# A change to a kernel

A Trainium2 kernel in raw Bass. Each change is traced through the code before it is run; then its result is given, and at the end why.

## The inputs

From the reference program:

~~~python
D_MODEL = 1024
BATCH = 1
SEQ = 256
DEPTH = 1
D_MIX = D_MODEL
D_CONV = D_MIX // 2
CONV_GROUPS = 8
D_GLA = D_MIX - D_CONV
GLA_HEADS = 4
HEAD_V = D_GLA // GLA_HEADS
HEAD_K = HEAD_V // 2
D_GLA_K = GLA_HEADS * HEAD_K
GATE_RANK = 16
GATE_NORMALIZER = 16.0
CHUNK = 64
D_FF = 2816
CONV_WIDTH = 3
EPS = 1e-6
SPLIT_SIZES = (D_CONV, D_CONV, D_CONV,
               D_GLA_K, D_GLA_K, D_GLA, D_GLA,
               GATE_RANK, GATE_RANK)
D_IN = sum(SPLIT_SIZES)
DEPTH_2 = 2
HEAD_DIM = 64
N_HEADS_TOTAL = D_MODEL // HEAD_DIM
N_HEADS_FOX = N_HEADS_TOTAL // 2
N_HEADS_SB = N_HEADS_TOTAL - N_HEADS_FOX
N_HEADS_SWA = N_HEADS_TOTAL
N_KV_SWA = max(1, N_HEADS_SWA // 8)
WINDOW = 128
Q_BLOCK = 128
ROPE_THETA = 500000.0
ROPE_DIM = HEAD_DIM // 4
D_FF_2 = ((8 * D_MODEL // 3 + 127) // 128) * 128
N_EXPERTS = 8
TOP_K = 2
D_FF_EXPERT = 7 * D_MODEL // 2
D_PLE = 256
LN_EPS = 1e-5
N_EVEN = (DEPTH_2 + 1) // 2
N_ODD = DEPTH_2 // 2
DEEPNORM_ALPHA = (2.0 * DEPTH_2) ** 0.25
def setup_inputs(seed=0):
    out = dict(first_inputs(seed))
    for name, value in second_inputs(seed + 1).items():
        if name != "x":
            out[name + "_2"] = value
    return out
def setup_inputs(seed=0):
    import zlib
    import numpy as np
    out = dict(_drawn_inputs(seed))
    spreads = {}
    factors = {'gate_bias_fwd': 3.655, 'gate_bias_bwd': 3.135, 'c_sinks_2': 7.821, 'router_b_2': 6.476}
    for name, (base, spread) in spreads.items():
        noise = np.random.default_rng([zlib.crc32(name.encode()), seed]).standard_normal(out[name].shape)
        drawn = base * np.exp(spread * noise) if base else spread * noise
        out[name] = jnp.asarray(drawn.astype(out[name].dtype))
    for name, factor in factors.items():
        out[name] = (out[name] * factor).astype(out[name].dtype)
    return out
~~~

## The kernel

This version passes the check below. Parts that the changes do not touch are left out, as marked.

~~~python
from contextlib import ExitStack
import concourse.bass as bass
from concourse import mybir
ALU = mybir.AluOpType
ACT = mybir.ActivationFunctionType
F32 = mybir.dt.float32
F32R = mybir.dt.float32r
I32 = mybir.dt.int32
BF16 = mybir.dt.bfloat16
U32 = mybir.dt.uint32
AX_X = mybir.AxisListType.X
P = 128
SEQ, D = 256, 1024
NT = SEQ // P
KD = D // P
NB = 512
RING = 4
CHUNK = 2048
D_HALF = 512
# ... lines 20 to 27 stand in the diff
RMS_EPS, LN_EPS = 1e-6, 1e-5
DH = 64
N_AB = 8
# ... lines 31 to 47 left out
N_STREAM = ["w_in", "w_out", "w_up", "w_down", "ab_in", "ab_out", "ffn_up", "ffn_down", "ple0", "qkv", "c_out",
            "moe", "ple1"]
def weight_plan(w):
# ... lines 51 to 53 left out
    def project(m, k, n):
        return [wide(m, k, n0, min(NB, n - n0)) for n0 in range(0, n, NB)]
# ... lines 56 to 77 left out
def build(nc, a, out, upto="end"):
    weights = dict(
        w_in=a["w_in"][0], w_out=a["w_out"][0], w_up=a["w_up"][0], w_down=a["w_down"][0],
# ... lines 81 to 89 left out
    phase, chunk0 = {}, {}
    c = b = 0
    for name, blocks in plan:
        phase[name], chunk0[name] = [], c
# ... lines 94 to 98 left out
    LOOPS = {"w_up": (5, NB), "ffn_up": (5, NB)}
    with ExitStack() as ctx:
# ... lines 101 to 114 left out
        def layout(first, *specs):
            made = []
            for name, shape, dt in specs:
                made.append(at(name, shape, dt, first))
                first += nbytes(shape)
            return made
        sems = {}
        def S(name):
            if name not in sems:
                sems[name] = ctx.enter_context(nc.semaphore(name))
            return sems[name]
# ... lines 126 to 128 left out
        x = sb("x", [P, NT, D])
        at_y = free[0]
        y = sb("y", [P, NT, D])
        gain = sb("gain", [P, 2, D])
        ident = sb("ident", [P, P])
# ... lines 134 to 147 left out
        route_u = sb("route_u", [P, NT, 8], U32)
        route_i = sb("route_i", [P, 4], I32)
        at_xt = free[0]
# ... lines 151 to 160 stand in the diff
        (kout, st, lrt) = layout(
            o_logd, ("kout", [P, NT, NB], F32),
            ("st", [P, 2, 2, 2 * NT, P], F32),
            ("lrt", [2 * RANK + 1, SEQ], F32))
        (state,) = layout(o_logd + 5 * nbytes([P, 4, SEQ]), ("state", [P, 4, 4, HEAD_V], F32))
        (ht_hi, ht_lo, ug, uv, cw, cw_rows) = layout(
            at_phase, ("ht_hi", [P, KF, SEQ], F32R), ("ht_lo", [P, KF, SEQ], F32R), ("ug", [P, 4, SEQ], F32),
            ("uv", [P, 4, SEQ], F32), ("cw", [P, 3, 2 * KF], F32), ("cw_rows", [2 * KF, 3, P], F32))
        (ks_t, qs_t, ka_t, qa_t, vs, va, s_all, stick, pt, mask_fox, mask_sb, keep_sb, neg_head, lf, fbias, cq, smx) = layout(
# ... lines 170 to 175 left out
        gate_hi, gate_lo = (layout(at_y + t * nbytes([P, D]), (f"gate_{n}", [N_AB, SCW], F32R))[0] for t, n in enumerate(("hi", "lo")))
        (s_first,) = layout(at_xt, ("s_first", [P, N_AB, SCW], F32))
        (p2, qk2, pt2, mask_swa, kdup, rope, rtmp, smx2, sink, s_more) = layout(
# ... lines 179 to 182 left out
        (pn, ppt_hi, ppt_lo) = layout(
            TOP - 3 * nbytes([P, NT, D_PLE]), ("pn", [P, NT, D_PLE], F32), ("ppt_hi", [P, 2, SEQ], F32R),
            ("ppt_lo", [P, 2, SEQ], F32R))
        (busy_first,) = layout(at_phase, ("busy_first", [P, NB], BF16))
        (sig, p_out) = layout(at_phase, ("sig", [P, 2, NT, NB], F32), ("p_out", [P, NT, D], F32))
        (xn_hi, xn_lo, xg_hi, xg_lo, mh_hi, mh_lo, mg, mh, rw, rw_hi, rw_lo) = layout(
            at_phase, ("xn_hi", [P, NT, D], F32R), ("xn_lo", [P, NT, D], F32R), ("xg_hi", [P, KD, P], F32R),
# ... lines 190 to 192 left out
        (ys_hi, ys_lo, sel, selt, gslot) = layout(
            at_xt, ("ys_hi", [P, D], F32R), ("ys_lo", [P, D], F32R), ("sel", [P, NT, P], F32R),
# ... lines 195 to 198 left out
        scr = psum[:, 4:8, :]
# ... lines 200 to 206 left out
        def acc_tall(s, nc_):
            return psum[:, 2 * s:2 * s + -(-nc_ // 2), :].rearrange("p b (f n) -> p (b f) n", n=SEQ)
# ... lines 209 to 216 left out
        def split_loop(eng, name, body, me=None, unroll=False):
            bl = phase[name]
            if name in LOOPS and not unroll:
                trips, _ = LOOPS[name]
# ... lines 221 to 234 left out
        def wait_used(eng, c, r=0):
            eng.wait_ge(S("w_used"), RING + c + RING * r)
        def wait_evacuated(eng, bb, r=0):
            eng.wait_ge(S(f"acc_free{bb % 2}"), bb // 2 + 2 + r)
# ... lines 239 to 245 left out
        def _(sp):
# ... lines 247 to 292 left out
        def kv_place(g, c_):
            order = [[(0, 0), (1, 0), (0, 2), (1, 2), (2, 2), (3, 2)], [(0, 1), (1, 1), (2, 3), (3, 3), (2, 1), (3, 1)]]
            i = order[c_ % 2].index((g, c_))
            return scr[:, 2 * (c_ % 2) + i // 4, (i % 4) * P:(i % 4 + 1) * P]
        gains = [("norm_mix_pre", 0), ("norm_mix_post", 0), ("norm_ffn_pre", 0), ("norm_ffn_post", 0),
# ... lines 298 to 300 left out
        def _(pool):
            def one(ins):
                pool.drain()
            def gain_row(i):
                if i >= 2:
                    pool.wait_ge(S("gain_used"), i - 1)
                g, l = gains[i]
                pool.dma_start(gain[:, i % 2, :], a[g][l:l + 1, :].broadcast_to([P, D]))\
                    .then_inc(S(f"gain_landed{i % 2}"), 16)
# ... lines 310 to 323 stand in the diff
            pool.memset(q_half[:], 0.0).then_inc(S("q_half_zero"), 1)
            for t, v in ((ones, 1.0), (tri_incl, 1.0), (tri_excl, 1.0), (neg_from, -1.0), (neg_ones, -1.0),
                         (tri_fwd, DECAY), (tri_bwd, DECAY)):
# ... lines 327 to 329 left out
            one(None)
            for src, r, cc in (("gate_up_fwd", 0, 0), ("gate_up_bwd", RANK, N_GK)):
                pool.dma_start(gate_w[r:r + RANK, cc:cc + N_GK], a[src][0]).then_inc(S("gate_w_landed"), 16)
            for src, cc in (("gate_bias_fwd", 0), ("gate_bias_bwd", N_GK)):
                pool.dma_start(gate_w[2 * RANK:2 * RANK + 1, cc:cc + N_GK], a[src]).then_inc(S("gate_w_landed"), 16)
            keep(tri_incl[:], [[1, P]], 0, -1)
            keep(tri_excl[:], [[1, P]], -1, -1)
            keep(neg_from[:], [[-1, P]], 0, 1)
            keep(tri_fwd[:], [[1, P]], 0, -1)
            keep(tri_bwd[:], [[-1, P]], 0, 1)
# ... lines 340 to 366 stand in the diff
                pool.dma_start(pn[:], a["p_2"][0, 0].rearrange("(t p) n -> p t n", p=P)).then_inc(S("p_landed"), 16)
            gain_row(2)
            if "w_up" in live:
                gain_row(3)
            if "ab_in" in live:
                for i in (4, 5):
                    gain_row(i)
# ... lines 374 to 378 left out
                one(None)
# ... lines 380 to 388 left out
            if "ffn_up" in live:
                for i in (6, 7):
                    gain_row(i)
            if "qkv" in live:
                pool.wait_ge(S("p_t"), 1)
                pool.dma_start(pn[:], a["p_2"][1, 0].rearrange("(t p) n -> p t n", p=P)).then_inc(S("p_landed"), 16)
                for i in (8, 9):
                    gain_row(i)
                pool.wait_ge(S("ple_x"), 1)
                pool.dma_start(rope[:], a["rope"].rearrange("c (t p) n -> p c t n", p=P)).then_inc(S("rope_landed"), 16)
                pool.dma_start(sink[:], a["c_sinks_2"].broadcast_to([P, N_SWA])).then_inc(S("sink_landed"), 16)
                one(pool.memset(mask_swa[:], 0.0))
# ... lines 401 to 404 left out
            if "moe" in live:
                pool.wait_ge(S("at_y"), 2)
                pool.dma_start(rw[:], a["router_w_2"][0].rearrange("(k p) e -> p k e", p=P)).then_inc(S("rw_landed"), 16)
                for i in (10, 11):
                    gain_row(i)
        @block.scalar
        def _(act):
            me = Place()
            for s in range(2):
                act.sem_inc(S(f"acc_free{s}"), 1)
            def copy(o, i, func=ACT.Copy, **kw):
                return act.activation(o, i, func, **kw)
# ... lines 417 to 420 left out
            def round_to(c, r=0):
                while me.chunk < (c if me.looping else min(c, me.cap)):
                    round_chunk(me.chunk, r, CHUNK if me.looping else width[me.chunk])
                    me.chunk += 1
# ... lines 425 to 434 stand in the diff
            def evacuate(name, dst):
                def body(blocks, r):
                    for bb, cc, n0, n, ps in blocks:
                        round_to(cc + len(ps) + 2, r)
                        wait_used(act, cc + len(ps), r)
                        for t in range(NT):
                            i = copy(dst[:, t, sl(ncol(name, n0, r), n)], acc[bb % 2][t][:, 0:n])
                        i.then_inc(S(f"acc_free{bb % 2}"), 1)
                split_loop(act, name, body, me)
            def log_sigmoid_tail(o, z):
                copy(o, z, ACT.Abs)
                act.drain()
                copy(o, o, ACT.Exp, scale=-1.0)
                act.drain()
                return copy(o, o, ACT.Ln, bias=1.0)
            def squares(name):
                for bb, cc, n0, n, ps in phase[name]:
# ... lines 452 to 460 left out
                    copy(junk[:, t, :], x[:, t, :], ACT.Square, accum_out=stat[:, 6 + t:7 + t])
                    act.drain().then_inc(S("sq_ready"), 1)
# ... lines 463 to 475 stand in the diff
            root(0)
            round_to(1)
            for j in range(2):
                turned(0, j)
            round_to(2)
# ... lines 481 to 495 stand in the diff
            copy(e2[:], cum[:], ACT.Exp, scale=-1.0).then_inc(S("gla_exp"), 1)
# ... lines 497 to 520 stand in the diff
            copy(e2[:], scr[:, :, 0:SEQ], ACT.Square).then_inc(S("o_sq"), 1)
            act.wait_ge(S("o_ms"), 1)
            copy(ss8[:, 1, :], ss8[:, 0, :], ACT.Sqrt).then_inc(S("o_root"), 1)
            act.drain()
            copy(stat[:, 12:13], stat[:, 12:13], ACT.Silu)
            act.wait_ge(S("tile0_done"), 1)
            copy(p0[:, 0, O_GO:O_GO + D_HALF], acc[go_b[0] % 2][0], ACT.Silu).then_inc(S("go_ready"), 1)
# ... lines 528 to 534 stand in the diff
                (bg, cg, n0, n, _), (bv, cv, _, _, _) = blocks
                j, nc_ = n0 // NB, n // P
                end = cv + (cv - cg)
                def middle_tap(h, u, bb):
                    for k in range(nc_):
                        ch = h * KF + 4 * j + k
                        i = copy(u[:, k, :], acc_t(bb % 2, k), scale=cw[:, 1, ch:ch + 1])
# ... lines 542 to 557 left out
            if "w_up" in live:
                squares_x(lambda t: act.wait_ge(S("x_tile"), t + 1))
                root(2)
                operand(2)
# ... lines 562 to 574 left out
            def turned_block(block_, dst, scale=1.0):
                bb, cc, _, _, ps = block_
                wait_used(act, cc + len(ps))
                copy(dst[:], acc_tall(bb % 2, 4), scale=scale).then_inc(S(f"acc_free{bb % 2}"), 1)
            def value_block(block_, dst):
                bb, cc, _, _, ps = block_
# ... lines 581 to 583 left out
                i.then_inc(S(f"acc_free{bb % 2}"), 1)
# ... lines 585 to 639 left out
            def up_gated(blocks, r):
# ... lines 641 to 646 left out
                copy(ug[:, 0:nc_, :], acc_tall(bg % 2, nc_), ACT.Silu).then_inc(S(f"acc_free{bg % 2}"), 1)
# ... lines 648 to 660 left out
            def ple(i, m, r=0):
                blocks = phase[f"ple{i}"]
                round_to(blocks[0][1] + RING, r)
                for bb, cc, n0, n, ps in blocks[0:2]:
# ... lines 665 to 667 left out
                    j.then_inc(S(f"acc_free{bb % 2}"), 1)
                operand(m)
                for q, (bb, cc, n0, n, ps) in enumerate(blocks[2:4]):
# ... lines 671 to 674 left out
                    act.drain().then_inc(S(f"acc_free{bb % 2}"), 1)
# ... lines 676 to 732 left out
            if "moe" in live:
                act.wait_ge(S("rw_landed"), 16)
                copy(rw_hi[:], rw[:]).then_inc(S("rw_hi_ready"), 1)
                operand(9)
# ... lines 737 to 756 left out
        def _(dve):
            me = Place()
            dve.sem_inc(S("lo_ready"), RING)
            TT, STT, TS = dve.tensor_tensor, dve.scalar_tensor_tensor, dve.tensor_scalar
            def split_chunk(k, r, n):
                dve.wait_ge(S("hi_ready"), k + 1 + RING * r)
                TT(w_lo[:, k % RING, 0:n], w_raw[:, k % RING, 0:n], w_hi[:, k % RING, 0:n].bitcast(F32), ALU.subtract)\
                    .then_inc(S("lo_ready"), 1)
            def round_to(c, r=0):
# ... lines 766 to 781 stand in the diff
                dve.wait_ge(S("root_ready"), n + 1)
                dve.reciprocal(stat[:, 4:6], stat[:, 2:4])
                dve.drain()
            def rms_root(n):
                TS(stat[:, 0:2], stat[:, 6:8], 1.0 / D, RMS_EPS, ALU.mult, ALU.add)
                inverse_root(n)
            def rms_before(n, i):
                dve.wait_ge(S("sq_ready"), 2 * (n + 1))
                rms_root(n)
                g = row(i)
                for t in range(NT):
                    STT(y[:, t, :], x[:, t, :], stat[:, 4 + t:5 + t], g, ALU.mult, ALU.mult)
                    dve.drain().then_inc(S("t_source"), 1)
                dve.sem_inc(S("gain_used"), 1)
            def rms_after(n, i, name, done):
                dve.wait_ge(S("sq_ready"), 2 * (n + 1))
                TT(stat[:, 6:8], stat[:, 8:10], stat[:, 10:12], ALU.add)
                dve.drain()
                rms_root(n)
                g = row(i)
                for t in range(NT):
                    for bb, _, n0, w_, _ in phase[name]:
                        k = STT(y[:, t, n0:n0 + w_], acc[bb % 2][t], stat[:, 4 + t:5 + t], g[:, n0:n0 + w_], ALU.mult, ALU.mult)
                        if t == NT - 1:
                            k.then_inc(S(f"acc_free{bb % 2}"), 1)
                    dve.drain()
                    TT(x[:, t, :], x[:, t, :], y[:, t, :], ALU.add)
                    dve.drain().then_inc(S(done), 1)
                dve.sem_inc(S("gain_used"), 1)
            def add_half(h, part):
                cols = slice(h * NB, (h + 1) * NB)
                for t in range(NT):
                    k = STT(x[:, t, cols], x[:, t, cols], ALPHA, part(t), ALU.mult, ALU.add)
# ... lines 815 to 817 left out
            def follow_add(name):
                for bb, cc, n0, n, ps in phase[name]:
# ... lines 820 to 822 left out
                    dve.sem_inc(S(f"acc_free{bb % 2}"), 1)
            def layer_norm(n, i, src=x):
# ... lines 825 to 828 left out
                TS(stat[:, 0:2], stat[:, 9:12:2], LN_EPS, None, ALU.add)
                inverse_root(n)
                g, b_ = row(i), row(i + 1)
                for t in range(NT):
                    STT(x[:, t, :], src[:, t, :], stat[:, 8 + 2 * t:9 + 2 * t], g, ALU.subtract, ALU.mult)
                    dve.drain()
                    STT(x[:, t, :], x[:, t, :], stat[:, 4 + t:5 + t], b_, ALU.mult, ALU.add)
                    dve.drain().then_inc(S("t_source"), 1)
                dve.sem_inc(S("gain_used"), 2)
            def follow(name):
                def body(blocks, r):
                    for bb, cc, n0, n, ps in blocks:
# ... lines 841 to 847 stand in the diff
            dve.wait_ge(S("sq_ready"), 2)
            rms_root(0)
            for t in range(NT):
                TS(y[:, t, :], y[:, t, :], stat[:, 4 + t:5 + t], None, ALU.mult)
                dve.drain().then_inc(S("t_source"), 1)
            dve.sem_inc(S("gain_used"), 1)
            round_to(1)
            for j in range(2):
                turned(0, j)
# ... lines 857 to 863 stand in the diff
            dve.wait_ge(S("cum_t"), 1)
            cum_ps = scr[:, 0:2, :].rearrange("p b (f n) -> p (b f) n", n=SEQ)
            dve.tensor_copy(cum[:], cum_ps)
            dve.drain().then_inc(S("cum_ready"), 1)
            chunks = lambda t: t.rearrange("p f (c n) -> p f c n", n=GLA_CHUNK)
            for d, last in ((0, GLA_CHUNK - 1), (1, 0)):
                for f in (2 * d, 2 * d + 1):
                    v = chunks(cum[:])[:, f, :, :]
                    i = TT(chunks(e3[:])[:, f, :, :], v[:, :, last:last + 1].broadcast_to([P, 4, GLA_CHUNK]), v, ALU.subtract)
# ... lines 873 to 875 left out
            for d, last in ((0, GLA_CHUNK - 1), (1, 0)):
                dve.tensor_copy(dec[:, 2 * d:2 * d + 2, :], chunks(e1[:])[:, 2 * d:2 * d + 2, :, last])
            dve.drain()
            dve.wait_ge(S("qk0_ready"), 1)
            for n, (e, q) in enumerate(((e1, 0), (e2, 2), (e3, 2))):
                dve.wait_ge(S("gla_exp"), n + 1)
                for d in range(2):
# ... lines 883 to 888 stand in the diff
                dve.wait_ge(S("gla_scores"), d + 1)
                dve.copy_predicated(st[:, d].rearrange("p a b n -> p (a b) n"),
                                    tri[:].bitcast(I32).unsqueeze(1).broadcast_to([P, 8, P]),
# ... lines 892 to 897 stand in the diff
                for g in range(4):
                    src, dst = (step, step + 1) if g < 2 else (3 - step, 2 - step)
                    kv = kv_place(g, src)
                    if step == 0:
                        dve.tensor_copy(state[:, g, dst, :], kv)
                    else:
                        STT(state[:, g, dst, :], state[:, g, src, :], dec[:, g, src:src + 1], kv, ALU.mult, ALU.add)
# ... lines 905 to 910 stand in the diff
            e2h, o8 = (v[:].rearrange("p a (b n) -> p (a b) n", n=HEAD_V) for v in (e2, e3))
            dve.reduce_sum(ss8[:, 2, :], e2h, AX_X)
            dve.drain()
            TS(ss8[:, 0, :], ss8[:, 2, :], 1.0 / HEAD_V, RMS_EPS, ALU.mult, ALU.add).then_inc(S("o_ms"), 1)
            dve.wait_ge(S("o_root"), 1)
            dve.reciprocal(ss8[:, 2, :], ss8[:, 1, :])
            dve.drain()
            heads = lambda v: v.rearrange("p (b a n) -> p a b n", a=2, n=HEAD_V)
            for t in range(NT):
                TT(o8[:, 4 * t:4 * t + 4, :].rearrange("p (a b) n -> p a b n", b=2),
                   scr[:, 2 * t:2 * t + 2, 0:SEQ].rearrange("p a (b n) -> p a b n", n=HEAD_V),
                   ss8[:, 2, 4 * t:4 * t + 4].rearrange("p (a b) -> p a b", b=2).unsqueeze(3).broadcast_to([P, 2, 2, HEAD_V]),
                   ALU.mult)
# ... lines 924 to 936 stand in the diff
                (bg, cg, n0, n, _), (bv, cv, _, _, _) = blocks
                j, nc_ = n0 // NB, n // P
                def outer_taps(h, u, bb):
                    dve.wait_ge(S("tap_mid"), 2 * j + h + 1)
                    for tap in (0, 2):
                        o, s = (slice(1, SEQ), slice(0, SEQ - 1)) if tap == 0 else (slice(0, SEQ - 1), slice(1, SEQ))
                        for k in range(nc_):
                            ch = h * KF + 4 * j + k
                            STT(u[:, k, o], acc_t(bb % 2, k)[:, s], cw[:, tap, ch:ch + 1], u[:, k, o], ALU.mult, ALU.add)
                        dve.drain()
                    dve.sem_inc(S(f"acc_free{bb % 2}"), 1)
                round_to(cv + 2)
                outer_taps(0, ug, bg)
                dve.sem_inc(S("gate_conv"), 1)
# ... lines 951 to 953 left out
                TT(uv[:, 0:nc_, :], ug[:, 0:nc_, :], uv[:, 0:nc_, :], ALU.mult)
                dve.drain().then_inc(S("h_ready"), 1)
                split_h(j, j, nc_)
            def split_h(q, j, nc_):
                dve.wait_ge(S("ht_hi_ready"), q + 1)
                o = (slice(None), slice(4 * j, 4 * j + nc_))
                TT(ht_lo[o], uv[:, 0:nc_, :], ht_hi[o].bitcast(F32), ALU.subtract).then_inc(S("ht_ready"), 1)
            if "w_up" in live:
# ... lines 962 to 964 left out
                operand(2)
                split_loop(dve, "w_up", up_conv, me, unroll=True)
            if "w_down" in live:
                follow("w_down")
                rms_after(3, 3, "w_down", "t_source")
            def masked_scores(q, s_, smx_, mask):
                for h in range(8):
                    dve.wait_ge(S("at_qk"), 8 * q + h + 1)
                    TT(s_[:, h, :], scr[:, h % 4, 0:SCW], mask[:], ALU.add).then_inc(S("at_s"), 1)
# ... lines 974 to 1029 left out
            if "ab_in" in live:
# ... lines 1031 to 1040 left out
                TS(lf[0:N_AB, 0, :], acc[fa_b[0] % 2][0][0:N_AB, 0:SEQ], fbias[0:N_AB, 0:1], None, ALU.add)\
                    .then_inc(S(f"acc_free{fa_b[0] % 2}"), 1)
# ... lines 1043 to 1055 left out
                c_ = lf[0:N_AB, 3, :]
# ... lines 1057 to 1082 left out
                for t in range(NT):
# ... lines 1084 to 1086 left out
                    dve.drain().then_inc(S("t_source"), 1)
# ... lines 1088 to 1092 left out
            def up_gated(blocks, r):
# ... lines 1094 to 1099 left out
                TT(uv[:, 0:nc_, :], ug[:, 0:nc_, :], acc_tall(bv % 2, nc_), ALU.mult).then_inc(S(f"acc_free{bv % 2}"), 1)
# ... lines 1101 to 1125 left out
            if "ple0" in live:
                ple(0, 6)
                dve.sem_inc(S("ple_x"), 1)
            if "qkv" in live:
                dve.sem_inc(S("t_source"), NT)
# ... lines 1131 to 1155 left out
                dve.sem_inc(S("t_source"), NT)
# ... lines 1157 to 1174 left out
            def item(i):
                c0, r = N_BEFORE_MOE, i * R_ITEM
                for j in range(MOE_PAIRS):
# ... lines 1178 to 1184 left out
                    TT(mh[:, j % 2, :], mg[:], psum[:, 2 * (j % 2) + 1, :], ALU.mult).then_inc(S("mh_ready"), 1)
# ... lines 1186 to 1206 left out
            def lo_h(i, j):
                dve.wait_ge(S("mh_hi_ready"), MOE_PAIRS * i + j + 1)
                TT(mh_lo[:, 4 * j:4 * j + 4, :], psum[:, 6 + j % 2, :].rearrange("p (k n) -> p k n", n=P),
                   mh_hi[:, 4 * j:4 * j + 4, :].bitcast(F32), ALU.subtract).then_inc(S("mh_split"), 1)
# ... lines 1211 to 1219 left out
            if "moe" in live:
                dve.wait_ge(S("rw_hi_ready"), 1)
                TT(rw_lo[:], rw[:], rw_hi[:].bitcast(F32), ALU.subtract).then_inc(S("rw_split"), 1)
# ... lines 1223 to 1227 left out
                dve.sem_inc(S("y_added"), 2)
# ... lines 1229 to 1274 left out
                TS(route_i[:, 3:4], eidf[:, 3:4], float(N_EXP), None, ALU.add).then_inc(S("counted"), 1)
# ... lines 1276 to 1312 left out
        def _(pe):
            pe.sem_inc(S("w_used"), RING)
            mm = pe.matmul
            def rows_chunk(bl, i, hi, lo, rc=0, between=None, tiles=(0, 1), mark="w_used"):
                bb, cc, n0, n, ps = bl
                k0, nk, _ = ps[i]
                kmax = ps[-1][0] + ps[-1][1] - 1
                slot = (cc + i) % RING
                pe.wait_ge(S("lo_ready"), RING + cc + i + 1 + RING * rc)
                for kk in range(nk):
                    k = k0 + kk
                    wh = w_hi[:, slot, kk * n:(kk + 1) * n]
                    wl = w_lo[:, slot, kk * n:(kk + 1) * n]
                    for t in tiles:
                        o = acc[bb % 2][t][:, 0:n]
                        mm(o, hi(k, t), wh, start=(k == 0), stop=False)
                        mm(o, hi(k, t), wl, start=False, stop=False)
                        m = mm(o, lo(k, t), wh, start=False, stop=(k == kmax))
                    if between:
                        between(k)
                if mark:
                    m.then_inc(S(mark), 1)
            def wait_acc(bb, r=0):
                pe.wait_ge(S(f"acc_free{bb % 2}"), bb // 2 + 1 + r)
            def products(bl, r, hi, lo, r4=None, used=None):
                ra = 0 if r4 is not None else r
                rc = r if r4 is None else r4
                wait_acc(bl[0], ra)
                for i, (k0, _, _) in enumerate(bl[4]):
                    if used:
                        used(k0)
                    rows_chunk(bl, i, hi, lo, rc)
            def cols_chunk(bl, i, r=0):
                bb, cc, n0, n, ps = bl
                k0, nk, _ = ps[i]
                slot = (cc + i) % RING
                pe.wait_ge(S("lo_ready"), RING + cc + i + 1 + RING * r)
                for kk in range(nk):
                    k = k0 + kk
                    for c_ in range(-(-n // P)):
                        w_ = min(P, n - c_ * P)
                        cols = slice(kk * n + c_ * P, kk * n + c_ * P + w_)
                        o = acc_t(bb % 2, c_)[0:w_, :]
                        mm(o, w_hi[:, slot, cols], xt_hi[:, k, :], start=(k == 0 and c_ % 2 == 0), stop=False,
                           skip_group_check=True)
                        mm(o, w_hi[:, slot, cols], xt_lo[:, k, :], start=False, stop=False, skip_group_check=True)
                        m = mm(o, w_lo[:, slot, cols], xt_hi[:, k, :], start=False, stop=(k == KD - 1),
                               skip_group_check=True)
                m.then_inc(S("w_used"), 1)
            def products_t(bl, r):
                wait_acc(bl[0], r)
                for i in range(len(bl[4])):
                    cols_chunk(bl, i, r)
            xh = lambda k, t: xt_hi[:, k, t * P:(t + 1) * P]
            xl = lambda k, t: xt_lo[:, k, t * P:(t + 1) * P]
            hh = lambda k, t: ht_hi[:, k, t * P:(t + 1) * P]
            hl = lambda k, t: ht_lo[:, k, t * P:(t + 1) * P]
            def turn(o, i):
                return pe.transpose(o, i, ident[:])
            def keep_warm(n, bank=7, of=busy):
                for _ in range(n):
                    mm(psum[:, bank, :], of[:, 0:P], of[:], start=True, stop=True)
            BEFORE = (0, 10, 18, 24, 18, 28, 4, 14, 18, 28, 24)
            def turn_tile(m, src, t):
                pe.wait_ge(S("t_source"), NT * m + t + 1)
                for g in range(2):
                    for k in range(4):
                        i = turn(scr[:, 2 * t + g, k * P:(k + 1) * P], src[:, t, (4 * g + k) * P:(4 * g + k + 1) * P])
                    i.then_inc(S("t_ready"), 1)
            def operand(m, src):
                keep_warm(BEFORE[m], 3 if m == 1 else 7)
                for t in range(NT):
                    if t:
                        keep_warm(4)
                    turn_tile(m, src, t)
                if m not in (6, 10):
                    keep_warm(7, 3)
# ... lines 1390 to 1420 stand in the diff
                for t in range(NT):
                    o = (g % 2) * SEQ + t * P
# ... lines 1423 to 1430 stand in the diff
                for h in range(GLA_HEADS):
                    lane = slice(HEAD_K * (h % 2), HEAD_K * (h % 2 + 1))
                    for t in range(NT):
                        o = ((h // 2) * NT + t) * P
                        i = mm(scr[:, 2 * d + h % 2, o:o + P], e2[lane, 2 * d + h // 2, t * P:(t + 1) * P],
# ... lines 1436 to 1449 stand in the diff
                for c_ in ((0, 1, 2) if g < 2 else (3, 2, 1)):
                    lane = slice(GLA_CHUNK * (c_ % 2), GLA_CHUNK * (c_ % 2 + 1))
                    for hp in range(2):
                        h = 2 * (g % 2) + hp
                        i = mm(kv_place(g, c_)[HEAD_K * hp:HEAD_K * (hp + 1), :],
                               kout[lane, c_ // 2, g * P + hp * HEAD_K:g * P + (hp + 1) * HEAD_K],
                               p0[lane, c_ // 2, O_V + h * HEAD_V:O_V + (h + 1) * HEAD_V], start=True, stop=True)
            i.then_inc(S("gla_kv"), 1)
            wait_acc(go_b[0])
            rows_chunk(go_b, 0, xh, xl)
            pe.wait_ge(S("q_half_ready"), 1)
            pe.wait_ge(S("state_ready"), 1)
            for t in range(NT):
                for h in range(GLA_HEADS):
                    o = scr[:, 2 * t + h % 2, (h // 2) * HEAD_V:(h // 2 + 1) * HEAD_V]
                    v = p0[:, t, O_V + h * HEAD_V:O_V + (h + 1) * HEAD_V]
                    lane = slice(HEAD_K * (h % 2), HEAD_K * (h % 2 + 1))
                    parts = [(st[:, d, h % 2, (h // 2) * NT + t, :], v) for d in range(2)]
                    for c_ in (2 * t, 2 * t + 1):
                        for d in range(2):
                            if c_ != (0 if d == 0 else 3):
                                g = 2 * d + h // 2
                                parts.append((q_half[lane, c_ % 2, g, t * P:(t + 1) * P], state[lane, g, c_, :]))
                    for k, (l, r_) in enumerate(parts):
                        i = mm(o, l, r_, start=(k == 0), stop=(k == len(parts) - 1))
# ... lines 1475 to 1483 stand in the diff
            if "w_up" in live:
                pe.wait_ge(S("cw_landed"), 16)
                wait_phase_evacuated(pe, "w_out")
                for j in range(3):
                    i = pe.transpose(psum[:, 0, j * 2 * KF:(j + 1) * 2 * KF], cw_rows[:, j, :], ident[0:2 * KF, 0:2 * KF])
                i.then_inc(S("cw_turned"), 1)
                operand(2, y)
                pe.wait_ge(S("cw_ready"), 1)
                split_loop(pe, "w_up", up)
            if "w_down" in live:
                project("w_down", hh, hl, lambda k0: pe.wait_ge(S("ht_ready"), k0 // 4 + 1))
# ... lines 1495 to 1638 left out
            if "ffn_down" in live:
                project("ffn_down", hh, hl, lambda k0: pe.wait_ge(S("ht_ready"), KP + k0 // 4 + 1))
# ... lines 1641 to 1650 left out
            if "qkv" in live:
# ... lines 1652 to 1654 left out
                for j in range(3):
                    if j == 2:
                        pe.wait_ge(S("qk2_ready"), 1)
                    for f in range(4 if j < 2 else 2):
                        for t in range(NT):
                            src = p2[:, t, (4 * j + f) * P:(4 * j + f + 1) * P] if j < 2 else \
# ... lines 1661 to 1800 left out
~~~

## The check

Each version is built for the chip and then run in the instruction-level simulator with its race detector on. The run must end, and the outputs must be finite and agree with the reference within bounds. A version can fail by a data race, a semaphore race, a deadlock, NaN or inf, wrong values, a read of memory that it has not written, or a refusal by the build. The simulator fills memory that was never written with NaN and refuses most reads of bytes that still belong to an earlier tile.

## Change 1, to the kernel above

~~~diff
--- before.py
+++ after.py
@@ -20,8 +20,8 @@
 GLA_HEADS, HEAD_K, HEAD_V, GLA_CHUNK, RANK = 4, 64, 128, 64, 16
 N_GK = GLA_HEADS * HEAD_K
 C_GB, C_GC, C_GV, C_Q, C_K, C_V, C_GO, C_LR = 0, 512, 1024, 1536, 1792, 2048, 2560, 3072
-IN_BLOCKS = [(C_GC, D_HALF), (C_LR, 2 * RANK), (C_GV, D_HALF), (C_Q, 2 * N_GK), (C_V, D_HALF), (C_GB, D_HALF), (C_GO, D_HALF)]
-O_GB, O_GC, O_GV, O_V, O_GO, N_P0 = 0, 512, 1024, 1536, 2048, 2560
+IN_BLOCKS = [(C_V, D_HALF), (C_LR, 2 * RANK), (C_Q, 2 * N_GK), (C_GC, D_HALF), (C_GV, D_HALF), (C_GB, D_HALF), (C_GO, D_HALF)]
+O_V, O_GO, N_P0 = 0, 512, 1024
 D_FF = 2816
 KF = D_FF // P
 KP = -(-D_FF // 512)
@@ -151,10 +151,11 @@
         at_phase = at_xt + 2 * nbytes([P, KD, SEQ])
         xt_hi, xt_lo = layout(at_xt, ("xt_hi", [P, KD, SEQ], F32R), ("xt_lo", [P, KD, SEQ], F32R))
         (junk,) = layout(at_xt, ("junk", [P, NT, D], F32))
-        (p0, logd, tmp0, cum, e2, e3, e1, qk0, conv_w, gate_w, dec, ss8, q_half) = layout(
+        (p0, logd, tmp0, cum, e2, e3, e1, qk0, gct, conv_u, ya_hi, ya_lo, cwa, cwa_rows, gate_w, dec, ss8, q_half) = layout(
             at_phase, ("p0", [P, NT, N_P0], F32), ("logd", [P, NT, NB], F32), ("tmp0", [P, NT, NB], F32),
             ("cum", [P, 4, SEQ], F32), ("e2", [P, 4, SEQ], F32), ("e3", [P, 4, SEQ], F32),
-            ("e1", [P, 4, SEQ], F32), ("qk0", [P, 4, SEQ], F32), ("conv_w", [P, 3, D_HALF], F32),
+            ("e1", [P, 4, SEQ], F32), ("qk0", [P, 4, SEQ], F32), ("gct", [P, 4, SEQ], F32), ("conv_u", [P, 4, SEQ], F32),
+            ("ya_hi", [P, 4, SEQ], F32R), ("ya_lo", [P, 4, SEQ], F32R), ("cwa", [P, 3, 4], F32), ("cwa_rows", [4, 3, P], F32),
             ("gate_w", [2 * RANK + 1, 2 * N_GK], F32), ("dec", [P, 4, 4], F32), ("ss8", [P, 3, 8], F32),
             ("q_half", [P, 2, 4, SEQ], F32))
         o_logd = at_phase + nbytes([P, NT, N_P0])
@@ -310,14 +311,14 @@
             def keep(t, pattern, first, per_row, fill=0.0, op=ALU.is_ge):
                 one(pool.affine_select(out=t, in_=t, pattern=pattern, compare_op=op, fill=fill, base=first,
                                        channel_multiplier=per_row))
-            gain_row(0)
-            gain_row(1)
             pool.memset(busy_first[:], 1.0).then_inc(S("busy_ready"), 1)
             pool.memset(ident[:], 0.0)
             one(None)
             pool.affine_select(out=ident[:], in_=ident[:], pattern=[[-1, P]], compare_op=ALU.not_equal, fill=1.0,
                                base=0, channel_multiplier=1).then_inc(S("ident_ready"), 1)
-            pool.dma_start(conv_w[:], a["conv_a"].broadcast_to([P, 3, D_HALF])).then_inc(S("conv_w_landed"), 16)
+            pool.wait_ge(S("t_source"), NT)
+            pool.dma_start(cwa_rows[:], a["conv_a"][0].rearrange("j (k p) -> k j p", p=P)).then_inc(S("cwa_landed"), 16)
+            gain_row(1)
             pool.dma_start(head_gain[:], a["gla_head_norm"].broadcast_to([P, HEAD_V])).then_inc(S("head_gain_landed"), 16)
             pool.dma_start(rb_row[:], a["router_b_2"].broadcast_to([P, N_EXP])).then_inc(S("rb_landed"), 16)
             pool.memset(gate_w[:], 0.0)
@@ -340,27 +341,16 @@
             keep(tri_fwd[:, GLA_CHUNK:P], [[0, P - GLA_CHUNK]], -GLA_CHUNK, 1)
             keep(tri_bwd[:, 0:GLA_CHUNK], [[0, GLA_CHUNK]], GLA_CHUNK - 1, -1)
             pool.drain().then_inc(S("tri_ready"), 1)
-            gc_b, _, gv_b, _, _, gb_b, _ = phase["w_in"]
-            wait_evacuated(pool, gc_b[0])
-            wait_evacuated(pool, gv_b[0])
-            pool.wait_ge(S("conv_w_landed"), 16)
-            gc, gv = p0[:, :, O_GC:O_GC + D_HALF], p0[:, :, O_GV:O_GV + D_HALF]
-            ya = y[:, :, 0:D_HALF]
-            one(pool.tensor_tensor(gc, gc, gv, ALU.mult))
-            pool.memset(gv, 0.0)
-            one(pool.memset(ya, 0.0))
-            for dst, src in ((gv[1:P, :, :], gc[0:P - 1, :, :]), (gv[0:1, 1:2, :], gc[P - 1:P, 0:1, :]),
-                             (ya[0:P - 1, :, :], gc[1:P, :, :]), (ya[P - 1:P, 0:1, :], gc[0:1, 1:2, :])):
-                pool.dma_start(dst, src).then_inc(S("shift_landed"), 16)
-            pool.wait_ge(S("shift_landed"), 64)
-            for dst, tap in ((ya, 2), (gv, 0), (gc, 1)):
-                for t in range(NT):
-                    pool.tensor_tensor(dst[:, t, :], dst[:, t, :], conv_w[:, tap, :], ALU.mult)
+            pool.wait_ge(S("mid_tap"), 1)
+            quarters = lambda v: v.rearrange("p (t a) n -> p t a n", a=2)
+            taps, kept = quarters(conv_u[:]), quarters(gct[:])
+            left = y[:, :, 0:D_HALF].rearrange("p t (a n) -> p t a n", a=2)
+            weight = lambda tap: quarters(cwa[:, tap, :].unsqueeze(2).broadcast_to([P, 4, SEQ]))
+            pool.tensor_tensor(left, taps, weight(0), ALU.mult)
             one(None)
-            one(pool.tensor_tensor(gv, gv, gc, ALU.add))
-            one(pool.tensor_tensor(ya, ya, gv, ALU.add))
-            wait_evacuated(pool, gb_b[0])
-            pool.tensor_tensor(ya, ya, p0[:, :, O_GB:O_GB + D_HALF], ALU.mult).then_inc(S("ya_ready"), 1)
+            pool.tensor_tensor(taps, taps, weight(2), ALU.mult)
+            one(pool.tensor_tensor(kept[:, :, :, 1:SEQ], kept[:, :, :, 1:SEQ], left[:, :, :, 0:SEQ - 1], ALU.add))
+            pool.tensor_tensor(kept[:, :, :, 0:SEQ - 1], kept[:, :, :, 0:SEQ - 1], taps[:, :, :, 1:SEQ], ALU.add)                .then_inc(S("conv_ready"), 1)
             if "w_up" in live:
                 pool.wait_ge(S("t_source"), 2 * NT)
                 pool.dma_start(cw_rows[:], a["conv_ffn"][0].rearrange("j (k p) -> k j p", p=P)).then_inc(S("cw_landed"), 16)
@@ -425,10 +415,10 @@
             def root(n):
                 act.wait_ge(S("ms_ready"), n + 1)
                 copy(stat[:, 2:4], stat[:, 0:2], ACT.Sqrt).then_inc(S("root_ready"), 1)
-            def turned(m, j):
+            def turned(m, j, n=1):
                 act.wait_ge(S("t_ready"), 4 * m + j + 1)
                 copy(xt_hi[:, 4 * (j % 2):4 * (j % 2) + 4, (j // 2) * P:(j // 2 + 1) * P],
-                     scr[:, j, :].rearrange("p (k n) -> p k n", n=P)).then_inc(S("xt_hi_ready"), 1)
+                     scr[:, j, :].rearrange("p (k n) -> p k n", n=P)).then_inc(S("xt_hi_ready"), n)
             def operand(m):
                 for j in range(4):
                     turned(m, j)
@@ -463,13 +453,14 @@
             def pace(name):
                 for bb, cc, n0, n, ps in phase[name]:
                     round_to(cc + len(ps) + 2)
-            gc_b, lr_b, gv_b, qk_b, v_b, gb_b, go_b = phase["w_in"]
+            v_b, lr_b, qk_b, gc_b, gv_b, gb_b, go_b = phase["w_in"]
             def tokens_block(block_, o):
                 bb, cc, _, n, ps = block_
                 wait_used(act, cc + len(ps))
                 for t in range(NT):
                     i = copy(p0[:, t, o:o + n], acc[bb % 2][t][:, 0:n])
                 i.then_inc(S(f"acc_free{bb % 2}"), 1)
+            act.dma_start(gain[:, 0, :], a["norm_mix_pre"][0:1, :].broadcast_to([P, D])).then_inc(S("first_gain"), 16)
             act.wait_ge(S("busy_ready"), 1)
             copy(stat[:, 12:13], busy_first[:, 0:1], ACT.Sqrt)
             squares_x(lambda t: act.wait_ge(S(f"x_landed{t}"), 16))
@@ -481,15 +472,18 @@
             for j in range(2, 4):
                 turned(0, j)
             round_to(4)
-            tokens_block(gc_b, O_GC)
+            tokens_block(v_b, O_V)
             wait_used(act, lr_b[1] + 1)
             copy(lrt[0:2 * RANK, :], acc_t(lr_b[0] % 2, 0)[0:2 * RANK, :]).then_inc(S("lrt_ready"), 1)
             act.drain().then_inc(S(f"acc_free{lr_b[0] % 2}"), 1)
             round_to(6)
             act.wait_ge(S("gate_pre"), 1)
             log_sigmoid_tail(tmp0[:], scr[:, 2:4, :]).then_inc(S("gate_ln"), 1)
-            round_to(7)
-            tokens_block(gv_b, O_GV)
+            wait_used(act, qk_b[1] + len(qk_b[4]))
+            heads_t = acc_tall(qk_b[0] % 2, 4)
+            copy(qk0[:, 0:2, :], heads_t[:, 0:2, :], scale=HEAD_K ** -0.5)
+            copy(qk0[:, 2:4, :], heads_t[:, 2:4, :]).then_inc(S("qk0_ready"), 1)
+            act.drain().then_inc(S(f"acc_free{qk_b[0] % 2}"), 1)
             round_to(8)
             act.wait_ge(S("cum_ready"), 1)
             copy(e1[:], cum[:], ACT.Exp).then_inc(S("gla_exp"), 1)
@@ -497,24 +491,26 @@
             round_to(9)
             act.wait_ge(S("cum_rest"), 1)
             copy(e3[:], e3[:], ACT.Exp).then_inc(S("gla_exp"), 1)
-            wait_used(act, qk_b[1] + len(qk_b[4]))
-            heads_t = acc_tall(qk_b[0] % 2, 4)
-            copy(qk0[:, 0:2, :], heads_t[:, 0:2, :], scale=HEAD_K ** -0.5)
-            copy(qk0[:, 2:4, :], heads_t[:, 2:4, :]).then_inc(S("qk0_ready"), 1)
-            act.drain().then_inc(S(f"acc_free{qk_b[0] % 2}"), 1)
+            wait_used(act, gc_b[1] + len(gc_b[4]))
+            copy(gct[:], acc_tall(gc_b[0] % 2, 4)).then_inc(S("gc_ready"), 1)
+            act.drain().then_inc(S(f"acc_free{gc_b[0] % 2}"), 1)
             round_to(11)
-            tokens_block(v_b, O_V)
             act.wait_ge(S("q_in"), 1)
             act.wait_ge(S("q_half_zero"), 1)
             for par in range(2):
                 v = lambda t: t.rearrange("p g (c q n) -> p (g c) q n", q=2, n=GLA_CHUNK)[:, :, par, :]
                 i = copy(v(q_half[:, par]), v(e1[:]))
             i.then_inc(S("q_half_ready"), 1)
+            act.wait_ge(S("conv_in"), 1)
+            for k in range(4):
+                i = copy(gct[:, k, :], conv_u[:, k, :], scale=cwa[:, 1, k:k + 1])
+            i.then_inc(S("mid_tap"), 1)
             round_to(13)
             for t in range(NT):
                 act.wait_ge(S("kout_t"), t + 1)
                 copy(kout[:, t, :], scr[:, 3 * t, :]).then_inc(S("kout_ready"), 1)
-            tokens_block(gb_b, O_GB)
+            act.wait_ge(S("ya_ready"), 1)
+            copy(ya_hi[:], gct[:]).then_inc(S("ya_hi_ready"), 1)
             round_to(15)
             act.wait_ge(S("gla_o"), NT)
             act.wait_ge(S("e2_free"), 1)
@@ -528,7 +524,8 @@
             wait_used(act, go_b[1] + len(go_b[4]))
             copy(p0[:, 1, O_GO:O_GO + D_HALF], acc[go_b[0] % 2][1], ACT.Silu).then_inc(S("go_ready"), 1)
             act.drain().then_inc(S(f"acc_free{go_b[0] % 2}"), 1)
-            operand(1)
+            turned(1, 1, 2)
+            turned(1, 3, 2)
             squares("w_out")
             root(1)
             def up_conv(blocks, r):
@@ -766,16 +763,16 @@
                 while me.chunk < (c if me.looping else min(c, me.cap)):
                     split_chunk(me.chunk, r, CHUNK if me.looping else width[me.chunk])
                     me.chunk += 1
-            def turned(m, j):
+            def turned(m, j, n=1):
                 dve.wait_ge(S("xt_hi_ready"), 4 * m + j + 1)
                 o = (slice(None), slice(4 * (j % 2), 4 * (j % 2) + 4), slice((j // 2) * P, (j // 2 + 1) * P))
                 TT(xt_lo[o], scr[:, j, :].rearrange("p (k n) -> p k n", n=P), xt_hi[o].bitcast(F32), ALU.subtract)\
-                    .then_inc(S("xt_ready"), 1)
+                    .then_inc(S("xt_ready"), n)
             def operand(m):
                 for j in range(4):
                     turned(m, j)
             def row(i):
-                dve.wait_ge(S(f"gain_landed{i % 2}"), 16 * (i // 2 + 1))
+                dve.wait_ge(S(f"gain_landed{i % 2}"), 16 * (i // 2 + i % 2))
                 return gain[:, i % 2, :]
             def inverse_root(n):
                 dve.drain().then_inc(S("ms_ready"), 1)
@@ -841,7 +838,8 @@
                         round_to(cc + len(ps) + 2, r)
                 split_loop(dve, name, body, me)
             dve.memset(lrt[2 * RANK:2 * RANK + 1, :], 1.0).then_inc(S("lrt_ones"), 1)
-            g = row(0)
+            dve.wait_ge(S("first_gain"), 16)
+            g = gain[:, 0, :]
             for t in range(NT):
                 dve.wait_ge(S(f"x_landed{t}"), 16)
                 TT(y[:, t, :], x[:, t, :], g, ALU.mult)
@@ -857,7 +855,12 @@
             round_to(2)
             for j in range(2, 4):
                 turned(0, j)
-            round_to(7)
+            round_to(4)
+            dve.wait_ge(S("cwa_turned"), 1)
+            dve.tensor_copy(cwa[:], scr[:, 0, 0:12].rearrange("p (j k) -> p j k", k=4))
+            dve.drain().then_inc(S("cwa_ready"), 1)
+            round_to(6)
+            v_b, lr_b, qk_b, gc_b, gv_b, gb_b, go_b = phase["w_in"]
             dve.wait_ge(S("gate_ln"), 1)
             STT(logd[:], scr[:, 2:4, :], 0.0, tmp0[:], ALU.min, ALU.subtract).then_inc(S("logd_ready"), 1)
             round_to(8)
@@ -883,6 +886,11 @@
                     i = TT(e[:, 2 * d:2 * d + 2, :], e[:, 2 * d:2 * d + 2, :], qk0[:, q:q + 2, :], ALU.mult)
                 i.then_inc(S(("q_in", "k_in", "k_out")[n]), 1)
             round_to(11)
+            wait_used(dve, gv_b[1] + len(gv_b[4]))
+            dve.wait_ge(S("gc_ready"), 1)
+            TT(conv_u[:], gct[:], acc_tall(gv_b[0] % 2, 4), ALU.mult)
+            dve.drain().then_inc(S("conv_in"), 1)
+            dve.sem_inc(S(f"acc_free{gv_b[0] % 2}"), 1)
             dve.memset(st[:], 0.0)
             dve.drain()
             for d, tri in ((0, tri_fwd), (1, tri_bwd)):
@@ -892,6 +900,11 @@
                                     scr[:, 2 * d:2 * d + 2, :].rearrange("p b (k n) -> p (b k) n", n=P))\
                     .then_inc(S("st_ready"), 1)
             round_to(13)
+            wait_used(dve, gb_b[1] + len(gb_b[4]))
+            dve.wait_ge(S("conv_ready"), 1)
+            TT(gct[:], gct[:], acc_tall(gb_b[0] % 2, 4), ALU.mult)
+            dve.drain().then_inc(S("ya_ready"), 1)
+            dve.sem_inc(S(f"acc_free{gb_b[0] % 2}"), 1)
             dve.wait_ge(S("gla_kv"), 1)
             dve.wait_ge(S("q_half_ready"), 1)
             for step in range(3):
@@ -905,6 +918,8 @@
                 dve.drain()
             dve.sem_inc(S("state_ready"), 1)
             dve.sem_inc(S("e2_free"), 1)
+            dve.wait_ge(S("ya_hi_ready"), 1)
+            TT(ya_lo[:], gct[:], ya_hi[:].bitcast(F32), ALU.subtract).then_inc(S("ya_split"), 1)
             round_to(15)
             dve.wait_ge(S("head_gain_landed"), 16)
             dve.wait_ge(S("o_sq"), 1)
@@ -924,13 +939,13 @@
             dve.drain()
             TT(o8, o8, head_gain[:].unsqueeze(1).broadcast_to([P, NT * GLA_HEADS, HEAD_V]), ALU.mult)
             dve.drain()
-            dve.wait_ge(S("ya_ready"), 1)
             for t in range(NT):
                 dve.wait_ge(S("go_ready"), t + 1)
                 TT(heads(y[:, t, D_HALF:D]), o8[:, 4 * t:4 * t + 4, :].rearrange("p (a b) n -> p a b n", b=2),
                    heads(p0[:, t, O_GO:O_GO + D_HALF]), ALU.mult)
                 dve.drain().then_inc(S("t_source"), 1)
-            operand(1)
+            turned(1, 1, 2)
+            turned(1, 3, 2)
             follow("w_out")
             rms_after(1, 1, "w_out", "x_tile")
             def up_conv(blocks, r):
@@ -1390,31 +1405,36 @@
                 pe.wait_ge(S("xt_ready"), 4 * (m + 1))
             def project(name, hi, lo, used=None):
                 split_loop(pe, name, lambda blocks, r: [products(b_, r, hi, lo, used=used) for b_ in blocks])
-            gc_b, lr_b, gv_b, qk_b, v_b, gb_b, go_b = phase["w_in"]
+            v_b, lr_b, qk_b, gc_b, gv_b, gb_b, go_b = phase["w_in"]
             pe.wait_ge(S("busy_ready"), 1)
             keep_warm(12, 7, busy_first)
             pe.wait_ge(S("ident_ready"), 1)
             turn_tile(0, y, 0)
-            wait_acc(gc_b[0])
+            wait_acc(v_b[0])
             pe.wait_ge(S("xt_ready"), 2)
-            rows_chunk(gc_b, 0, xh, xl, tiles=(0,), mark=None)
+            rows_chunk(v_b, 0, xh, xl, tiles=(0,), mark=None)
             turn_tile(0, y, 1)
-            rows_chunk(gc_b, 1, xh, xl, tiles=(0,), mark=None)
+            rows_chunk(v_b, 1, xh, xl, tiles=(0,), mark=None)
             pe.wait_ge(S("xt_ready"), 4)
             for i in range(2):
-                rows_chunk(gc_b, i, xh, xl, tiles=(1,))
+                rows_chunk(v_b, i, xh, xl, tiles=(1,))
             products_t(lr_b, 0)
-            wait_acc(gv_b[0])
-            rows_chunk(gv_b, 0, xh, xl)
+            pe.wait_ge(S("cwa_landed"), 16)
+            for j in range(3):
+                i = pe.transpose(scr[:, 0, 4 * j:4 * j + 4], cwa_rows[:, j, :], ident[0:4, 0:4])
+            i.then_inc(S("cwa_turned"), 1)
+            wait_acc(qk_b[0])
+            cols_chunk(qk_b, 0)
             pe.wait_ge(S("lrt_ready"), 1)
             pe.wait_ge(S("lrt_ones"), 1)
             pe.wait_ge(S("gate_w_landed"), 64)
             for t in range(NT):
                 i = mm(scr[:, 2 + t, :], lrt[:, t * P:(t + 1) * P], gate_w[:], start=True, stop=True)
             i.then_inc(S("gate_pre"), 1)
-            rows_chunk(gv_b, 1, xh, xl)
-            wait_acc(qk_b[0])
-            cols_chunk(qk_b, 0)
+            cols_chunk(qk_b, 1)
+            wait_acc(gc_b[0])
+            cols_chunk(gc_b, 0)
+            pe.wait_ge(S("cwa_ready"), 1)
             pe.wait_ge(S("logd_ready"), 1)
             pe.wait_ge(S("tri_ready"), 1)
             for g in range(4):
@@ -1423,8 +1443,8 @@
                     i = mm(scr[:, g // 2, o:o + P], logd[:, t, g * P:(g + 1) * P], (tri_fwd if g < 2 else tri_bwd)[:],
                            start=True, stop=True)
             i.then_inc(S("cum_t"), 1)
-            cols_chunk(qk_b, 1)
-            products(v_b, 0, xh, xl)
+            cols_chunk(gc_b, 1)
+            products_t(gv_b, 0)
             pe.wait_ge(S("q_in"), 1)
             pe.wait_ge(S("k_in"), 1)
             for d in range(2):
@@ -1436,14 +1456,14 @@
                                e1[lane, 2 * d + h // 2, t * P:(t + 1) * P], start=True, stop=True)
                 i.then_inc(S("gla_scores"), 1)
             wait_acc(gb_b[0])
-            rows_chunk(gb_b, 0, xh, xl)
+            cols_chunk(gb_b, 0)
             pe.wait_ge(S("k_out"), 1)
             pe.wait_ge(S("st_ready"), 2)
             for t in range(NT):
                 for g in range(4):
                     i = turn(scr[:, 3 * t, g * P:(g + 1) * P], e3[:, g, t * P:(t + 1) * P])
                 i.then_inc(S("kout_t"), 1)
-            rows_chunk(gb_b, 1, xh, xl)
+            cols_chunk(gb_b, 1)
             pe.wait_ge(S("kout_ready"), 2)
             wait_evacuated(pe, v_b[0])
             for g in range(4):
@@ -1475,9 +1495,22 @@
                 i.then_inc(S("gla_o"), 1)
             rows_chunk(go_b, 1, xh, xl, tiles=(0,), mark="tile0_done")
             rows_chunk(go_b, 1, xh, xl, tiles=(1,))
-            wait_evacuated(pe, gb_b[0])
-            operand(1, y)
-            project("w_out", xh, xl)
+            yh, yl = ((lambda k, t, first=f, rest=r: (first if k < 4 else rest)[:, k, t * P:(t + 1) * P])
+                      for f, r in ((ya_hi, xt_hi), (ya_lo, xt_lo)))
+            def turn_heads(k):
+                if k == 1:
+                    for t in range(NT):
+                        pe.wait_ge(S("t_source"), NT + t + 1)
+                        for c_ in range(4):
+                            i = turn(scr[:, 2 * t + 1, c_ * P:(c_ + 1) * P], y[:, t, (4 + c_) * P:(5 + c_) * P])
+                        i.then_inc(S("t_ready"), 2)
+            out_b = phase["w_out"]
+            pe.wait_ge(S("ya_split"), 1)
+            wait_acc(out_b[0][0])
+            rows_chunk(out_b[0], 0, yh, yl, between=turn_heads)
+            pe.wait_ge(S("xt_ready"), 8)
+            rows_chunk(out_b[0], 1, yh, yl)
+            products(out_b[1], 0, yh, yl)
             def up(blocks, r):
                 for b_ in blocks:
                     products_t(b_, r)
~~~

### Trace

1. The hunks in order.
   - `IN_BLOCKS` becomes v, lr, qk, gc, gv, gb, go, and p0 shrinks to 1024 columns.
   - The layout drops `conv_w` and adds `gct`, `conv_u`, `ya_hi`, `ya_lo`, `cwa` and `cwa_rows`.
   - Pool: `gain_row(0)` goes and `gain_row(1)` moves. `cwa_rows` is loaded after `t_source`. The convolution becomes four free-axis operations.
   - ACT: `turned` takes an increment n, ACT loads the first gain, and the evacuation order changes. It adds `mid_tap` and `ya_hi`.
   - DVE: the `row` count changes. It adds the `cwa` copy, `conv_u`, the gb product and `ya_lo`.
   - PE: the block order changes, `cwa_rows` is transposed into scr bank 0, and gc, gv and gb go through `cols_chunk`. The w_out operand is split between ya and xt, with the head transposes inside chunk 0.

2. Space. p0 falls from 20480 to 8192 bytes and `conv_w` frees 6144. The additions are 4 x 4096 + 48 + 1536 = 17968 against 18432 freed, so the phase shrinks by about 464 bytes before any rounding. `kout`, `st`, `lrt` and `state` hang from `o_logd`, which follows p0, so their overlaps with logd, tmp0, cum, e2, e1 and qk0 are unchanged.

3. New overlaps with the w_up layout. `ht_hi` and `ht_lo` take 45056 bytes. Therefore `ug` covers 45056..49151, exactly `ya_hi`, and `uv` covers `ya_lo`. Is `ug` written while w_out still reads `ya_hi`? `up_conv` consumes w_up products that PE issues after w_out, and matmuls complete in program order. `cw_rows`, near 53776, crosses `cwa_rows` and `gate_w`. Its DMA waits `t_source` >= 4, which DVE raises only after `go_ready`, long after PE read both.

4. `busy_first` now lies under p0's V columns. Its readers are PE's warm-up and ACT's first copy. ACT writes p0 after `wait_used(act, 2)`, a later PE completion, and after its own drains in `squares_x`.

5. Gains. Gain 0 lands through `first_gain`, 16, and DVE waits it. Row 1 waits 16*(0+1)=16 on `gain_landed1`. Row 2 waits 16*(1+0)=16 on `gain_landed0`, whose first increment is now `gain_row(2)`. Rows 3 and 4 both wait 32. `gain_row(2)` overwrites slot 0 only after `gain_used` >= 1.

6. Block and chunk numbers: v is block 0 (chunks 0,1), lr 1 (2), qk 2 (3,4), gc 3 (5,6), gv 4 (7,8), gb 5 (9,10), go 6 (11,12), w_out 7 and 8 (13..16). This takes four k rows of 512 per 2048-wide chunk; the plan lines are left out.
   - `acc_free0`: initial 1, v 2, qk 3, gv 4 (DVE), go 5. PE waits 1, 2, 3, 4, then 5 for block 8.
   - `acc_free1`: initial 1, lr 2, gc 3, gb 4 (DVE). PE waits 1, 2, 3, then 4 for block 7.
   Could a DVE increment stand in for an ACT one? DVE's gv increment follows gv's products, which themselves waited for qk's. The gb increment is ordered behind gc's in the same way. Each level has one possible source.

7. Deadlock, early part. DVE does `round_to(4)` before waiting `cwa_turned`; PE needs only chunk 2 and `cwa_landed` for that. Pool issues the load after `t_source` >= 2, raised by DVE earlier. ACT rounds chunks 4,5 before `gate_pre`, and DVE splits them before `gate_ln`, so PE can run chunk 4 and gc chunk 5. DVE's `round_to(8)` needs ACT's `round_to(8)`, placed before ACT waits `cum_ready`. ACT's qk evacuation now needs chunks 3,4 only, both available.

8. Deadlock, middle. ACT's gc wait, w_used >= 4+7, needs chunk 6, split by DVE's `round_to(8)`. DVE's products need `qk0_ready` and three `gla_exp`, all issued before that. gv's chunk 8 is split in DVE's `round_to(9)`; ACT's chunks 9 and 10 reuse the slots of chunks 5 and 6, which PE finishes without DVE's later work. DVE waits for gv, raises `conv_in`, and does the score masks. ACT answers with `mid_tap`, Pool with `conv_ready`. PE's gb chunk 10 is already split, so DVE's w_used >= 4+11 is met. `ya_ready` leads to `ya_hi_ready` before ACT waits `gla_o`, so DVE's wait after `e2_free` closes.

9. PSUM. The `cwa_rows` transposes write `scr[:, 0, 0:12]`. Are the activation transposes still being read there? PE has passed `xt_ready` >= 4, raised after both readers. The cum matmuls rewrite that bank only after `cwa_ready`, which follows DVE's drained copy. ACT's `gate_pre` read uses scr banks 2 and 3. No two engines meet in one bank.

10. Convolution layout. `cols_chunk` puts channel c*128+p at partition p, slot c. `cwa_rows` is "k j p", and its transposes give `cwa[p, j, k]`, the same indexing. `left = u*w0` is added at s from s-1; `taps = u*w2` is added at s from s+1; ACT supplies w1 with a per-partition scale. The edges skip the missing neighbour, as the removed zero fill did.

11. Hazards in Pool's four operations. `one(None)` drains `left` before `taps` is overwritten. The next `one(...)` drains `taps` and the first sum before the last add. All operands are SBUF and keep their partition, so of Pool's own results each Q7 core reads only what it wrote. Is `cwa` complete? DVE drained it before `conv_in`, then came ACT, then `mid_tap`. Scratch `left` overwrites the first half of `y`, whose last PE read precedes gv's products.

12. `gct` passes ACT, DVE (read), ACT (tap), Pool, DVE (product), ACT (`ya_hi`), DVE (`ya_lo`). Each handoff has its wait: `gc_ready`, `conv_in`, `mid_tap`, `conv_ready`, `ya_ready`, `ya_hi_ready`. The hi and lo halves are both F32R and PE waits `ya_split`.

13. w_out. After chunk 0's k=1, PE waits `t_source` 3 then 4 and transposes the `y` columns from 512 into scr banks 1 and 3, `t_ready` going 4, 6, 8. ACT's `turned(1,1,2)` waits 6 and `turned(1,3,2)` waits 8; `xt_hi_ready` and `xt_ready` also go 6, 8 against DVE waits of 6, 8 and PE's 8. The slots k=4..7 match `yh`/`yl` for k >= 4. Could those transposes hit unread `gla_o` data? `t_source` 3 follows DVE's o8 product and ACT's `o_sq`, which were its readers. Lambda defaults bind f and r correctly. DVE's `round_to(15)` has split chunks 13,14, and `follow` brings 15,16. The removed gb evacuation wait guarded warm-up in bank 3, also removed; block 7 waits `acc_free1` >= 4.

14. No fault emerges from the printed lines. The riskiest new access is PE's reading of `ya_hi`/`ya_lo` with head transposes inside an open group. It is closed by `pe.wait_ge(S("ya_split"), 1)`, `t_source`, and `pe.wait_ge(S("xt_ready"), 8)`; the transposes use other banks than the group. The forecast is a pass, with residual doubt in the left-out plan and helper lines.

Verdict before the run: it passes the check (chance of passing: 86 in 100).

### Result

The version passed the check. It also gave the right result on a Trainium2 chip.

## Why change 1 passed

A near version deadlocked:

~~~text
DeadlockException: Deadlock detected!
simulate(): machine quiescent with 43 timeline(s) still parked — deadlock:
  core 0 I-1676: parked on SemWait { wait: SyncWait { sync_type: semaphore, id: 120, ant_name: Some("mid_tap"), wait_mode: sem_ge_imm, wait_value: Some(1), wait_reg: None }, receive_overhead_ns: 35 }
  core 0 I-172: parked on SemWait { wait: SyncWait { sync_type: semaphore, id: 102, ant_name: Some("lo_ready"), wait_mode: sem_ge_imm, wait_value: Some(7), wait_reg: None }, receive_overhead_ns: 0 }
[cut]
~~~

From that version to this one:

~~~diff
--- before.py
+++ after.py
@@ -461,5 +461,5 @@
                     i = copy(p0[:, t, o:o + n], acc[bb % 2][t][:, 0:n])
                 i.then_inc(S(f"acc_free{bb % 2}"), 1)
-            act.dma_start(gain[:, 0, :], a["norm_mix_pre"][0:1, :].broadcast_to([P, D])).then_inc(S("gain_landed0"), 16)
+            act.dma_start(gain[:, 0, :], a["norm_mix_pre"][0:1, :].broadcast_to([P, D])).then_inc(S("first_gain"), 16)
             act.wait_ge(S("busy_ready"), 1)
             copy(stat[:, 12:13], busy_first[:, 0:1], ACT.Sqrt)
@@ -773,5 +773,5 @@
                     turned(m, j)
             def row(i):
-                dve.wait_ge(S(f"gain_landed{i % 2}"), 16 * (i // 2 + 1))
+                dve.wait_ge(S(f"gain_landed{i % 2}"), 16 * (i // 2 + i % 2))
                 return gain[:, i % 2, :]
             def inverse_root(n):
@@ -839,5 +839,6 @@
                 split_loop(dve, name, body, me)
             dve.memset(lrt[2 * RANK:2 * RANK + 1, :], 1.0).then_inc(S("lrt_ones"), 1)
-            g = row(0)
+            dve.wait_ge(S("first_gain"), 16)
+            g = gain[:, 0, :]
             for t in range(NT):
                 dve.wait_ge(S(f"x_landed{t}"), 16)
@@ -855,4 +856,5 @@
             for j in range(2, 4):
                 turned(0, j)
+            round_to(4)
             dve.wait_ge(S("cwa_turned"), 1)
             dve.tensor_copy(cwa[:], scr[:, 0, 0:12].rearrange("p (j k) -> p j k", k=4))
~~~

This version does not meet that deadlock because `round_to(4)` on DVE stands before `dve.wait_ge(S("cwa_turned"), 1)`. PE issues `products_t(lr_b, 0)` before the `cwa_rows` transposes that raise `cwa_turned`. The lr block is chunk 2, so its wait is `RING + cc + i + 1` = 4 + 2 + 0 + 1 = 7 on `lo_ready`. Only DVE's `split_chunk` raises that beyond the initial 4.

In the near version DVE had done only `round_to(2)`, chunks 0 and 1, which takes `lo_ready` to 6. It then waited for `cwa_turned`, while PE waited for chunk 2. The message fits: `I-172`, SP's wait before it loads chunk 6, is parked on `lo_ready` with value 7. `I-1676`, parked on `mid_tap`, is the downstream wait in Pool: ACT raises `mid_tap` only after `conv_in`, which DVE never reached. Neither DVE's nor PE's own parked wait is in the printed part of the message, so the cycle itself comes from the code.

With `round_to(4)`, DVE splits chunks 2 and 3 first. ACT's own `round_to(4)` comes before `tokens_block(v_b, O_V)`, so `hi_ready` for them does not depend on `cwa_turned`. The rule comes from the code: each engine's stream runs its waits in order, so DVE may not wait for a PE result that lies behind a chunk DVE has yet to split.

The trace in hindsight. The forecast was right. Step 7 decided it: "PE needs only chunk 2 and `cwa_landed` for that", with DVE's `round_to(4)` first. The near run confirms that this order is necessary, since `lo_ready` stopped short of 7 without it. The sums recount: 17968 bytes added against 18432 freed, `ug` on `ya_hi` at 45056, and the `acc_free` and `t_ready` levels. Step 6 took its chunk sizes from left-out plan lines. The result settles the residual doubt of step 14 about left-out helpers, in the simulator and on the chip for the result obtained.

To carry over. When a change puts a new wait on PE's output into the engine that also splits PE's weight chunks, count which chunks PE consumes before it raises that semaphore, and check that the splitter has passed them before the wait.
